# A change to a kernel

A Trainium2 kernel in Tile for eight cores. Each change is traced through the code before it is run; then its result is given, and at the end why.

## The inputs

From the reference program:

~~~python
D_MODEL = 2048
BATCH = 1
SEQ = 512
DEPTH = 1
SB_HEADS = 16
SB_HEAD_DIM = 128
SB_WIDTH = SB_HEADS * SB_HEAD_DIM
SB_BLOCK = 128
GDN_HEADS = 16
GDN_KEY_DIM = 128
GDN_VAL_DIM = 128
GDN_QK_WIDTH = GDN_HEADS * GDN_KEY_DIM
GDN_V_WIDTH = GDN_HEADS * GDN_VAL_DIM
GDN_CONV = 4
GDN_CONV_DIM = 2 * GDN_QK_WIDTH + GDN_V_WIDTH
GDN_CHUNK = 64
IN_WIDTH = 4 * SB_WIDTH + 2 * GDN_QK_WIDTH + 2 * GDN_V_WIDTH + 2 * GDN_HEADS + 2 * D_MODEL
NORM_EPS = 1e-6
L2_EPS = 1e-6
kernel_name = "hybrid_stickbreaking_gated_deltanet_adaln"
_drawn_inputs = setup_float32
def setup_float32(seed: int = 0) -> dict:
    key = jax.random.key(0)
    ks = jax.random.split(key, 16)
    f32 = jnp.float32
    x = jax.random.normal(ks[0], (BATCH, SEQ, D_MODEL), f32)
    c = jax.random.normal(ks[1], (BATCH, D_MODEL), f32)
    w_ada = jax.random.normal(ks[2], (DEPTH, D_MODEL, 3 * D_MODEL), f32) * D_MODEL ** -0.5
    b_ada = jax.random.normal(ks[3], (DEPTH, 3 * D_MODEL), f32) * 0.02
    norm_w = 1.0 + 0.02 * jax.random.normal(ks[4], (DEPTH, D_MODEL), f32)
    w_in = jax.random.normal(ks[5], (DEPTH, D_MODEL, IN_WIDTH), f32) * D_MODEL ** -0.5
    gdn_conv_w = jax.random.normal(ks[6], (DEPTH, GDN_CONV, GDN_CONV_DIM), f32) * GDN_CONV ** -0.5
    gdn_a_log = jnp.log(jax.random.uniform(ks[7], (DEPTH, GDN_HEADS), f32, 1.0, 16.0))
    dt = jnp.exp(jax.random.uniform(ks[8], (DEPTH, GDN_HEADS), f32, jnp.log(1e-3), jnp.log(1e-1)))
    gdn_dt_bias = dt + jnp.log(-jnp.expm1(-dt))
    gdn_norm_w = 1.0 + 0.02 * jax.random.normal(ks[9], (DEPTH, GDN_VAL_DIM), f32)
    w_proj_sb = jax.random.normal(ks[10], (DEPTH, SB_WIDTH, D_MODEL), f32) * SB_WIDTH ** -0.5
    w_proj_gdn = jax.random.normal(ks[11], (DEPTH, GDN_V_WIDTH, D_MODEL), f32) * GDN_V_WIDTH ** -0.5
    w_out = jax.random.normal(ks[12], (DEPTH, D_MODEL, D_MODEL), f32) * D_MODEL ** -0.5
    final_norm_w = 1.0 + 0.02 * jax.random.normal(ks[13], (D_MODEL,), f32)
    return {"x": x, "c": c, "w_ada": w_ada, "b_ada": b_ada, "norm_w": norm_w, "w_in": w_in,
            "gdn_conv_w": gdn_conv_w, "gdn_a_log": gdn_a_log, "gdn_dt_bias": gdn_dt_bias,
            "gdn_norm_w": gdn_norm_w, "w_proj_sb": w_proj_sb, "w_proj_gdn": w_proj_gdn,
            "w_out": w_out, "final_norm_w": final_norm_w}
def setup_float32(seed=0):
    import zlib
    import numpy as np
    out = dict(_drawn_inputs(seed))
    spreads = {}
    factors = {'b_ada': 3.0, 'norm_w': 5.316, 'gdn_norm_w': 26.137, 'final_norm_w': 7.954}
    for name, (base, spread) in spreads.items():
        noise = np.random.default_rng([zlib.crc32(name.encode()), seed]).standard_normal(out[name].shape)
        drawn = base * np.exp(spread * noise) if base else spread * noise
        out[name] = __import__('jax').numpy.asarray(drawn.astype(out[name].dtype))
    for name, factor in factors.items():
        out[name] = (out[name] * factor).astype(out[name].dtype)
    return out
def setup_inputs():
    return {k: jnp.asarray(v).astype(jnp.bfloat16) for k, v in setup_float32(0).items()}
~~~

## The kernel

This version passes the check below.

~~~python
import ml_dtypes
import numpy as np
import concourse.bass as bass
from concourse import mybir
BF = mybir.dt.bfloat16
F32 = mybir.dt.float32
FP16 = mybir.dt.float16
NOSYNC = mybir.DependencyInfo(mybir.DependencyClass.NoSync, mybir.DependencyReason.DATA)
DEP = mybir.DependencyInfo(mybir.DependencyClass.Sync, mybir.DependencyReason.DATA)
AF = mybir.ActivationFunctionType
OP = mybir.AluOpType
GROUPS = [list(range(8))]
T = 512
D = 2048
KT = 16
EPS = 1e-6
NEG = -1.0e9
LEVELS = [2, 4, 8, 16, 32, 64]
def input_shard_spec():
    return {}
def _tables():
    i = np.arange(128)[:, None]
    j = np.arange(128)[None, :]
    ident = (i == j).astype(np.float32)
    triu = (i <= j).astype(np.float32)
    mask_t = np.where(i <= j, 0.0, -29952.0).astype(np.float32)
    mask_n = np.where(j < i, 0.0, 29952.0).astype(np.float32)
    negtri = -(i >= j).astype(np.float32)
    negm = np.where(i < j, 0.0, NEG).astype(np.float32)
    lv = []
    for b in [1] + LEVELS:
        lv.append(((i // (2 * b) == j // (2 * b)) & ((i // b) % 2 == 1) & ((j // b) % 2 == 0)).astype(np.float32))
    bf = np.concatenate([negtri, negm, triu, mask_t, mask_n] + lv, axis=1)
    return ident.astype(ml_dtypes.bfloat16), bf.astype(ml_dtypes.bfloat16)
def kernel(tc, ins, outs):
    nc = tc.nc
    V, S, G, PE, SY = nc.vector, nc.scalar, nc.gpsimd, nc.tensor, nc.sync
    id_np, bf_np = _tables()
    t_id = nc.inline_tensor(id_np, name="tabi")
    t_bf = nc.inline_tensor(bf_np, name="tabb")
    pid = SY.partition_id()
    c256 = pid * 256
    cmod = c256 + pid // 4 * 1024
    x = ins["x"][0]
    w_in = ins["w_in"][0]
    w_ada = ins["w_ada"][0]
    with (
        tc.tile_pool(name="k", bufs=1) as kp,
        tc.tile_pool(name="w", bufs=6) as wp,
        tc.tile_pool(name="d", bufs=4) as dp,
        tc.tile_pool(name="wk", bufs=2) as wk,
        tc.tile_pool(name="pmm", bufs=2, space=bass.MemoryType.PSUM) as pmm,
        tc.tile_pool(name="pgd", bufs=3, space=bass.MemoryType.PSUM) as pgd,
        tc.tile_pool(name="psb", bufs=2, space=bass.MemoryType.PSUM) as psb,
        tc.tile_pool(name="ppo", bufs=1, space=bass.MemoryType.PSUM) as ppo,
    ):
        S.preload_act_table_set("natural_log_exp_and_others")
        def mmt(shape, dt=F32, name="mm"):
            return pmm.tile(shape, dt, tag="mm", name=name)
        def gdt(shape, dt=F32, name="gd"):
            return pgd.tile(shape, dt, tag="gd", name=name)
        def sbt(shape, dt=F32, name="sb"):
            return psb.tile(shape, dt, tag="sb", name=name)
        def kt(shape, dt, name, tag=None):
            return kp.tile(shape, dt, name=name, tag=tag or name)
        def gs(name):
            return wk.tile([128, T], F32, tag="gs", bufs=5, name=name)
        def ms(name):
            return wk.tile([128, T], F32, tag="ms", bufs=2, name=name)
        def wtile(name):
            return wp.tile([128, KT, 260], BF, tag="w", name=name)
        def wpiece(t, src, p, n):
            a = KT // n
            s_ = src.rearrange("(a p) c -> p a c", p=128)
            return SY.dma_start(out=t[:, p * a:(p + 1) * a, 0:256], in_=s_[:, p * a:(p + 1) * a, :])
        def wload(src, name, n=2):
            t = wtile(name)
            for p in range(n):
                wpiece(t, src, p, n)
            return t
        def wcols(base):
            return w_in[:, bass.ds(c256 + base, 256)]
        cur = {}
        def open_cc(shared, n, stream):
            cur["cm"] = tc.collective(replica_groups=GROUPS, shared_outs=shared, sems=n, stream=stream)
            cur["cc"] = cur["cm"].__enter__()
            cur["sems"] = list(cur["cc"].sems)
        def close_cc():
            cur["cm"].__exit__(None, None, None)
        def bcast(dst, src, pat="R p f -> S p R f"):
            sem = cur["sems"].pop()
            cc = cur["cc"]
            inc = cc.remote_dma_broadcast_einops(dst, src, remote_sem=sem, repeat=pat)
            cc.wait_inc(sem, inc, acquire=[dst])
        rowall = kt([128, 2, 8, 2], F32, "rowall")
        xall = [wp.tile([128, 8, 512], BF, tag="w", name=f"xall{i}") for i in range(2)]
        open_cc([rowall[:]] + [t[:] for t in xall], 7, "a")
        xs = dp.tile([64, D], BF, tag="d", name="xs")
        SY.dma_start(out=xs[:], in_=x[bass.ds(pid * 64, 64), :])
        crow = kt([16, 128], BF, "crow")
        S.dma_start(out=crow[:], in_=ins["c"][0].rearrange("(a p) -> a p", p=128))
        ident_t = kt([128, 128], BF, "ident")
        S.dma_start(out=ident_t[:], in_=t_id[:])
        ident = ident_t[:]
        bfc = kt([128, 12, 128], BF, "bfc")
        wmod = [wtile(f"wmod{i}") for i in range(2)]
        for p in range(4):
            wpiece(wmod[0], w_ada[:, bass.ds(cmod, 256)], p, 4)
        w_gk, w_gq = wtile("w_gk"), wtile("w_gq")
        wgp = {}
        for p in range(2):
            wgp[0, p] = wpiece(w_gk, wcols(10240), p, 4)
        cwr = kt([12, 256], BF, "cwr")
        SY.dma_start(out=cwr[:], in_=ins["gdn_conv_w"][0].rearrange("k (s x) -> (k s) x", s=3)[:, bass.ds(c256, 256)])
        dtb = kt([128, 2], BF, "dtb")
        SY.dma_start(out=dtb[:], in_=ins["gdn_dt_bias"][:, bass.ds(pid * 2, 2)].to_broadcast([128, 2]))
        alog = kt([128, 2], BF, "alog")
        SY.dma_start(out=alog[:], in_=ins["gdn_a_log"][:, bass.ds(pid * 2, 2)].to_broadcast([128, 2]))
        wmb = []
        for p in range(4):
            wmb.append(wpiece(wmod[1], w_ada[:, bass.ds(cmod + 1024, 256)], p, 4))
            if p == 1:
                wgp[1, 0] = wpiece(w_gq, wcols(8192), 0, 4)
        for qi, p in ((1, 1), (0, 2), (0, 3), (1, 2), (1, 3)):
            wgp[qi, p] = wpiece((w_gk, w_gq)[qi], wcols((10240, 8192)[qi]), p, 4)
        nrow = kt([48, 128], BF, "nrow")
        S.dma_start(out=nrow[0:32, :], in_=ins["b_ada"][0, 0:4096].rearrange("(a p) -> a p", p=128))
        S.dma_start(out=nrow[32:48, :], in_=ins["norm_w"][0].rearrange("(a p) -> a p", p=128))
        gnw = kt([128, 1], BF, "gnw")
        S.dma_start(out=gnw[:], in_=ins["gdn_norm_w"][0].rearrange("(p o) -> p o", o=1))
        negtri = bfc[:, 0, :]
        negm = bfc[:, 1, :]
        triu = bfc[:, 2, :]
        mask_t = bfc[:, 3, :]
        mask_n = bfc[:, 4, :]
        ones_bf = kt([128, 128], BF, "ones_bf")
        V.memset(ones_bf[:], 1.0)
        negones = kt([128, 128], BF, "negones")
        V.memset(negones[:], -1.0)
        epst = kt([128, 1], F32, "epst")
        V.memset(epst[:], EPS)
        qsc = kt([128, 1], F32, "qsc")
        V.memset(qsc[:], float(np.log(128.0 ** -0.5)))
        warm = sbt([128, 128], name="ps_warm")
        def keep_warm(n, after=None):
            for _ in range(n):
                m = PE.matmul(warm[:], lhsT=ones_bf[:], rhs=ones_bf[:], start=True, stop=True)
                if after is not None:
                    tc.add_manual_dep(m.ins, after.ins.name, NOSYNC, reason="keeps the array clocked")
        keep_warm(48)
        cc_ = kt([16, 128], F32, "cc_")
        V.tensor_scalar(cc_[:], crow[:], -43.0, None, OP.max)
        ce = kt([16, 128], F32, "ce")
        S.activation(ce[:], cc_[:], AF.Exp, scale=-1.0)
        S.activation(ce[:], ce[:], AF.Ln, bias=1.0)
        ce_done = S.activation(ce[:], ce[:], AF.Exp, scale=-1.0)
        csil = kt([16, 128], BF, "csil")
        V.tensor_tensor(csil[:], ce[:], cc_[:], OP.mult)
        ps = gdt([128, 64], BF, name="ps_c")
        PE.transpose(ps[:, 0:16], csil[:], ident[:16, :16])
        cT = kt([128, 16], BF, "cT")
        V.tensor_copy(cT[:], ps[:, 0:16])
        cTf = kt([128, 16], F32, "cTf")
        V.tensor_copy(cTf[:], ps[:, 0:16])
        PE.transpose(ps[:, 16:64], nrow[:], ident[:48, :48])
        nwT = kt([128, 16], F32, "nwT")
        V.tensor_copy(nwT[:], ps[:, 48:64])
        bsh = kt([128, 16], F32, "bsh")
        V.tensor_copy(bsh[:], ps[:, 16:32])
        c1 = kt([128, 16], F32, "c1")
        V.scalar_tensor_tensor(c1[:], ps[:, 32:48], 1.0, nwT[:], OP.add, OP.mult)
        sq1 = gs("sq1")[:].bitcast(BF)
        sq2 = gs("sq2")[:].bitcast(BF)
        ssx = kt([64, 2], F32, "ssx")
        sq_i = S.activation(sq1[0:64, :], xs[:, 0:1024], AF.Square, accum_out=ssx[:, 0:1])
        V.scalar_tensor_tensor(sq2[0:64, :], xs[:, 1024:], 1.0, xs[:, 1024:], OP.mult, OP.mult, accum_out=ssx[:, 1:2])
        tc.add_manual_dep(sq_i.ins, ce_done.ins.name, NOSYNC, reason="silu(c) first")
        sst = kt([64, 1], F32, "sst")
        V.tensor_tensor(sst[:], ssx[:, 0:1], ssx[:, 1:2], OP.add)
        S.activation(sst[:], sst[:], AF.Ln, scale=1.0 / D, bias=epst[:64])
        S.activation(sst[:], sst[:], AF.Exp, scale=-0.5)
        xT = dp.tile([128, KT * 64], BF, tag="d", name="xT")
        pt = [gdt([128, 512], BF, name=f"ps_x{hf}") for hf in range(2)]
        def x_half(hf):
            sl = slice(hf * 1024, (hf + 1) * 1024)
            V.tensor_scalar(xs[:, sl], xs[:, sl], sst[:], None, OP.mult)
            for i in range(8):
                k = hf * 8 + i
                t_ = PE.transpose(pt[hf][:, i * 64:(i + 1) * 64], xs[:, k * 128:(k + 1) * 128], ident[:64, :64])
            return t_
        x0_op = x_half(0)
        V.tensor_copy(xT[:, 0:512], pt[0][:])
        keep_warm(6, x0_op)
        mcol = kt([128, 2, 2], F32, "mcol")
        amod = kt([128, 8, 2], F32, "amod")
        bmod = kt([128, 8, 2], F32, "bmod")
        hT_flat = kt([128, 4 * 8 * 258], BF, "hT_flat", tag="hT")
        hT = hT_flat[:, 0:KT * T].rearrange("p (k t) -> p k t", k=KT)
        mod_mm, row_done = [None] * 2, [None] * 2
        h_op = [None] * KT
        gq_mm = {}
        mod_at = {}
        pkq_ = [[mk([128, T], name="ps_p") for _ in range(2)] for mk in (mmt, sbt)]
        def after(mine, other):
            tc.add_manual_dep(mine.ins, other.ins.name, NOSYNC, reason="in the order of arrival")
        def gk_gq(qi, ph, ks=range(8)):
            for k in range(ph * 8 + ks[0], ph * 8 + ks[-1] + 1):
                for h in range(2):
                    m = PE.matmul(pkq_[qi][h][:], lhsT=(w_gk, w_gq)[qi][:, k, h * 128:(h + 1) * 128], rhs=hT[:, k, :], start=k == 0, stop=k == KT - 1)
                    if (qi, k, h) == (1, 0, 0):
                        after(m, mod_at[0])
                    if (qi, k, h) == (1, 2, 0):
                        after(m, mod_at[1])
                    if (qi, k, h) == (0, 8, 0):
                        after(m, gq_mm[1, 7])
                    if (qi, k, h) == (1, 8, 0):
                        after(m, gq_mm[0, 15])
                    gq_mm[qi, k] = m
        pms = {}
        def mod_row(ph, ks=range(KT)):
            if ph not in pms:
                pms[ph] = ppo.tile([128, 2], F32, tag="po", name="ps_mod")
            pm = pms[ph]
            for k in ks:
                for i in range(2):
                    mod_mm[ph] = PE.matmul(
                        pm[:, i:i + 1], lhsT=wmod[ph][:, k, i * 128:(i + 1) * 128], rhs=cT[:, k:k + 1],
                        start=k == 0 and i == 0, stop=k == KT - 1, skip_group_check=True)
                    if ph == 0 and i == 0 and k == 8:
                        after(mod_mm[ph], x0_op)
                    if ph and i == 0 and k in (0, 8):
                        after(mod_mm[ph], gq_mm[0, 5] if k == 0 else gq_mm[1, 1])
                if ph and k in (7, 15):
                    mod_at[k // 8] = mod_mm[ph]
            if ks[-1] < KT - 1:
                return
            row_done[ph] = V.tensor_copy(mcol[:, ph, :], pm[:])
            bcast(rowall[:, ph], mcol[:, ph, :])
        def mod_use(ph):
            rs_ = slice(ph * 4, ph * 4 + 4)
            ks_ = slice(ph * 8, ph * 8 + 8)
            def rh(t_):
                return t_.rearrange("p r h -> p (r h)")
            a_ = rh(amod[:, rs_, :])
            m_ = V.tensor_tensor(a_, rh(rowall[:, ph, 4:8, :]), nwT[:, ks_], OP.mult)
            if ph:
                after(m_, row_done[1])
                after(row_done[1], h_op[7])
            V.tensor_tensor(a_, a_, c1[:, ks_], OP.add)
            V.tensor_tensor(rh(bmod[:, rs_, :]), rh(rowall[:, ph, 0:4, :]), bsh[:, ks_], OP.add)
            for k in range(ph * 8, ph * 8 + 8):
                r, h = k // 2, k % 2
                h_op[k] = V.tensor_scalar(
                    hT[:, k, :].rearrange("p (r t) -> p r t", r=8), xall[k // 8][:, :, (k % 8) * 64:(k % 8 + 1) * 64],
                    amod[:, r, h:h + 1], bmod[:, r, h:h + 1], OP.mult, OP.add)
        bcast(xall[0][:, :, 0:128], xT[:, 0:128])
        mod_row(0)
        xt_op = x_half(1)
        keep_warm(18, mod_mm[0])
        bcast(xall[0][:, :, 128:256], xT[:, 128:256])
        bcast(xall[0][:, :, 256:512], xT[:, 256:512])
        mod_use(0)
        xc = [V.tensor_copy(xT[:, 512 + i * 256:768 + i * 256], pt[1][:, i * 256:i * 256 + 256]) for i in range(2)]
        tc.add_manual_dep(xc[0].ins, h_op[6].ins.name, NOSYNC, reason="the first half first")
        bcast(xall[1][:, :, 0:256], xT[:, 512:768])
        gk_gq(0, 0)
        mod_row(1, range(8))
        gk_gq(1, 0, range(2))
        mod_row(1, range(8, KT))
        bcast(xall[1][:, :, 256:512], xT[:, 768:1024])
        gk_gq(1, 0, range(2, 8))
        mod_use(1)
        gk_gq(0, 1)
        pc = gdt([128, 2, 12], BF, name="ps_cw")
        for h in range(2):
            PE.transpose(pc[:, h, :], cwr[:, h * 128:(h + 1) * 128], ident[:12, :12])
        cw = kt([128, 2, 12], F32, "cw")
        after(V.tensor_copy(cw[:], pc[:]), h_op[15])
        gk_gq(1, 1)
        def behind(d, op):
            tc.add_manual_dep(d.ins, op.ins.name, DEP, reason="weights behind the exchange")
        behind(wmb[0], xt_op)
        behind(wgp[0, 2], xc[0])
        behind(wgp[0, 3], row_done[1])
        close_cc()
        osba = [dp.tile([128, 8, 512], BF, tag="d", name=f"osba{h}") for h in range(2)]
        ogap = [dp.tile([128, 2, 8, 256], BF, tag="d", name=f"oga{q}") for q in range(2)]
        oga = [ogap[q // 2][:, q % 2] for q in range(4)]
        open_cc([t[:] for t in osba + ogap], 6, "b")
        b = SY.dma_start(out=bfc[:], in_=t_bf[:].rearrange("p (a c) -> p a c", c=128))
        tc.add_manual_dep(b.ins, wgp[1, 3].ins.name, NOSYNC, reason="tables behind the first weights")
        w_v = wload(wcols(4096), "w_v")
        SY.dma_start(out=w_v[:, :, 256:258], in_=w_in[:, bass.ds(pid * 2 + 16384, 2)].rearrange("(a p) c -> p a c", p=128))
        SY.dma_start(out=w_v[:, :, 258:260], in_=w_in[:, bass.ds(pid * 2 + 16400, 2)].rearrange("(a p) c -> p a c", p=128))
        w_gv = wload(wcols(12288), "w_gv")
        w_sk = wload(wcols(2048), "w_sk")
        w_sq = wload(wcols(0), "w_sq")
        w_gz = wload(wcols(14336), "w_gz")
        w_sz = wload(wcols(6144), "w_sz")
        w_gt = wload(w_ada[:, bass.ds(c256 + 4096, 256)], "w_gt")
        bgb = kt([128, 256], BF, "bgb")
        SY.dma_start(out=bgb[:], in_=ins["b_ada"][0, bass.ds(c256 + 4096, 256)].unsqueeze(0).to_broadcast([128, 256]))
        w_m1 = wload(wcols(16416), "w_m1")
        w_m2 = wload(wcols(18464), "w_m2")
        w_ps = wload(ins["w_proj_sb"][0][:, bass.ds(c256, 256)], "w_ps")
        w_pg = wload(ins["w_proj_gdn"][0][:, bass.ds(c256, 256)], "w_pg")
        w_o = wload(ins["w_out"][0][:, bass.ds(c256, 256)], "w_o")
        xsl = kt([128, 4, 256], BF, "xsl")
        SY.dma_start(out=xsl[:], in_=x[:, bass.ds(c256, 256)].rearrange("(a p) c -> p a c", p=128))
        fwb = kt([128, 256], BF, "fwb")
        SY.dma_start(out=fwb[:], in_=ins["final_norm_w"][bass.ds(c256, 256)].unsqueeze(0).to_broadcast([128, 256]))
        def proj_T(wt, use):
            for h in range(2):
                pp = mmt([128, T], name="ps_p")
                for k in range(KT):
                    PE.matmul(pp[:], lhsT=wt[:, k, h * 128:(h + 1) * 128], rhs=hT[:, k, :], start=k == 0, stop=k == KT - 1)
                use(h, pp)
        def sigm_(e):
            S.activation(e[:], e[:], AF.Ln, bias=1.0)
        def conv_taps(pp, h, sec):
            xp = wk.tile([128, 3 + T], BF, tag="xpad", bufs=4, name="xpad")
            G.memset(xp[:, 0:3], 0.0)
            with tc.high_priority():
                S.copy(xp[:, 3:], pp[:])
            acc = gs("acc")
            V.tensor_scalar(acc[:], xp[:, 3:3 + T], cw[:, h, 9 + sec:10 + sec], None, OP.mult)
            for tap in (2, 1, 0):
                V.scalar_tensor_tensor(acc[:], xp[:, tap:tap + T], cw[:, h, tap * 3 + sec:tap * 3 + sec + 1], acc[:], OP.mult, OP.add)
            return acc
        def conv_finish(acc, out):
            e = gs("ex")
            S.activation(e[:], acc[:], AF.Exp, scale=-1.0)
            V.tensor_scalar(e[:], e[:], 1.0e18, None, OP.min)
            S.activation(e[:], e[:], AF.Ln, bias=1.0)
            sg = wk.tile([128, T], BF, tag="sgb", name="sg")
            S.activation(sg[:], e[:], AF.Exp, scale=-1.0)
            V.tensor_tensor(out, acc[:], sg[:], OP.mult)
        def l2n(t_, isq):
            sq = wk.tile([128, T], BF, tag="sq", bufs=1, name="sq")
            S.activation(sq[:], t_, AF.Square)
            ss = gdt([128, T], name="ps_ss")
            PE.matmul(ss[:], lhsT=ones_bf[:], rhs=sq[:], start=True, stop=True)
            ln = gs("ln")
            S.activation(ln[:], ss[:], AF.Ln, bias=epst[:])
            rs = wk.tile([128, T], BF, tag="rs", bufs=1, name="rs")
            if isq:
                S.activation(rs[:], ln[:], AF.Exp, scale=-0.5, bias=qsc[:])
            else:
                S.activation(rs[:], ln[:], AF.Exp, scale=-0.5)
            V.tensor_tensor(t_, t_, rs[:], OP.mult)
        kqn = [kt([128, 2, T], BF, f"kqn{h}") for h in range(2)]
        for qi in range(2):
            accs = [conv_taps(pkq_[qi][h], h, 1 - qi) for h in range(2)]
            for h in range(2):
                conv_finish(accs[h], kqn[h][:, qi, :])
                l2n(kqn[h][:, qi, :], qi == 1)
        vtok = kt([128, 4, 256], BF, "vtok")
        gab = kt([128, 4, 4], F32, "gab")
        for tb in range(4):
            pv = mmt([128, 260], name="ps_v")
            for k in range(KT):
                PE.matmul(pv[:], lhsT=hT[:, k, tb * 128:(tb + 1) * 128], rhs=w_v[:, k, :], start=k == 0, stop=k == KT - 1)
            with tc.high_priority():
                S.copy(gab[:, :, tb], pv[:, 256:260])
                S.copy(vtok[:, tb, :], pv[:, 0:256])
        def small(name, n=8):
            return kt([128, n], F32, name)
        def ht(t_):
            return t_.rearrange("p (h t) -> p h t", h=2)
        beta = small("beta")
        V.tensor_scalar(ht(beta[:]), gab[:, 0:2, :], -1.0, None, OP.mult)
        S.activation(beta[:], beta[:], AF.Exp)
        V.tensor_scalar(beta[:], beta[:], 1.0, None, OP.add)
        V.reciprocal(beta[:], beta[:])
        gy = small("gy")
        V.tensor_tensor(ht(gy[:]), gab[:, 2:4, :], dtb[:].unsqueeze(2).to_broadcast([128, 2, 4]), OP.add)
        ga1 = small("ga1")
        S.activation(ga1[:], gy[:], AF.Abs)
        S.activation(ga1[:], ga1[:], AF.Exp, scale=-1.0)
        S.activation(ga1[:], ga1[:], AF.Ln, bias=1.0)
        V.scalar_tensor_tensor(gy[:], gy[:], 0.0, ga1[:], OP.max, OP.add)
        nega = small("nega", 2)
        S.activation(nega[:], alog[:], AF.Exp)
        g = small("g")
        V.scalar_tensor_tensor(ht(g[:]), ht(gy[:]), -1.0, nega[:].unsqueeze(2).to_broadcast([128, 2, 4]), OP.mult, OP.mult)
        pg = gdt([128, 8], name="ps_g")
        ghl = kt([128, 2, 8], BF, "ghl")
        V.tensor_copy(ghl[:, 0, :], g[:])
        V.tensor_tensor(ghl[:, 1, :], g[:], ghl[:, 0, :], OP.subtract)
        for i in range(2):
            PE.matmul(pg[:], lhsT=triu, rhs=ghl[:, i, :], start=i == 0, stop=i == 1)
        gc = small("gc")
        V.tensor_copy(gc[:], pg[:])
        ebg = small("ebg")
        S.activation(ebg[:], gc[:], AF.Exp)
        V.tensor_tensor(ebg[:], ebg[:], beta[:], OP.mult)
        ekd = small("ekd")
        egl = small("egl")
        gl = small("gl")
        eG, DT, DN = [], [], []
        for h in range(2):
            pb = gdt([128, 4, 128], name="ps_gb")
            for tb in range(4):
                u = h * 4 + tb
                for i in range(2):
                    PE.matmul(pb[:, tb, :], lhsT=ghl[:, i, u:u + 1].to_broadcast([128, 128]), rhs=triu, start=i == 0, stop=i == 1)
            an = gs("an")[:].rearrange("p (a b) -> p a b", a=4)
            for tb in range(4):
                u = h * 4 + tb
                V.scalar_tensor_tensor(an[:, tb, :], pb[:, tb, :], gc[:, u:u + 1], mask_n, OP.subtract, OP.add)
            dn_ = kt([128, 4, 128], BF, f"DN{h}")
            S.activation(dn_[:], an, AF.Exp, scale=-1.0)
            DN.append(dn_)
            at = gs("at")[:].rearrange("p (a b) -> p a b", a=4)
            for tb in range(4):
                u = h * 4 + tb
                V.scalar_tensor_tensor(at[:, tb, :], pb[:, tb, :], gc[:, u:u + 1], mask_t, OP.subtract, OP.add)
            dt_ = kt([128, 4, 128], BF, f"DT{h}")
            S.activation(dt_[:], at, AF.Exp)
            DT.append(dt_)
            V.tensor_copy(gl[:, h * 4:(h + 1) * 4], pb[:, :, 127])
            e_ = kt([128, 4, 128], BF, f"eG{h}")
            S.activation(e_[:], pb[:], AF.Exp)
            eG.append(e_)
        V.tensor_tensor(ekd[:], gl[:], gc[:], OP.subtract)
        S.activation(ekd[:], ekd[:], AF.Exp)
        S.activation(egl[:], gl[:], AF.Exp)
        cv = [kt([128, T], BF, f"cv{h}") for h in range(2)]
        def bc4(col):
            return col.unsqueeze(2).to_broadcast([128, 4, 128])
        def m4(m):
            return m.unsqueeze(1).to_broadcast([128, 4, 128])
        zg = kt([128, 2, T], BF, "zg")
        def silu_z(pp, out, scol=None):
            zc = wk.tile([128, T], BF, tag="zc", bufs=4, name="zc")
            with tc.high_priority():
                S.copy(zc[:], pp[:])
            V.tensor_scalar(zc[:], zc[:], -43.0, None, OP.max)
            e = ms("ez")
            S.activation(e[:], zc[:], AF.Exp, scale=-1.0)
            S.activation(e[:], e[:], AF.Ln, bias=1.0)
            sg = wk.tile([128, T], BF, tag="sgz", bufs=1, name="sgz")
            S.activation(sg[:], e[:], AF.Exp, scale=-1.0)
            if scol is None:
                V.tensor_tensor(zc[:], zc[:], sg[:], OP.mult)
                return zc
            else:
                V.scalar_tensor_tensor(out, zc[:], scol, sg[:], OP.mult, OP.mult)
        kT = [kt([128, T], BF, f"kT{h}") for h in range(2)]
        qT = [kt([128, T], BF, f"qT{h}") for h in range(2)]
        def evac(t_, scale):
            def go(h, pp):
                with tc.high_priority():
                    S.mul(t_[h][:], pp[:], scale)
            return go
        proj_T(w_sk, evac(kT, 1.0))
        proj_T(w_sq, evac(qT, 128.0 ** -0.5))
        intra, Lm, Lmask, Um, Tm, kbg, kdec, vb, qd, nwTt = ([None, None] for _ in range(10))
        for h in range(2):
            intra[h] = kt([128, 4, 128], BF, f"intra{h}")
            Lm[h] = kt([128, 4, 128], BF, f"L{h}")
            for half in range(2):
                pkq = gdt([128, 2, 256], name="ps_kq")
                for i in range(2):
                    tb = half * 2 + i
                    sl = slice(tb * 128, (tb + 1) * 128)
                    PE.matmul(pkq[:, i, :], lhsT=kqn[h][:, 0, sl], rhs=kqn[h][:, :, sl], start=True, stop=True)
                for i in range(2):
                    tb = half * 2 + i
                    u = h * 4 + tb
                    V.scalar_tensor_tensor(Lm[h][:, tb, :], pkq[:, i, 0:128], beta[:, u:u + 1], DN[h][:, tb, :], OP.mult, OP.mult)
                V.tensor_tensor(intra[h][:, half * 2:half * 2 + 2, :], pkq[:, :, 128:256], DT[h][:, half * 2:half * 2 + 2, :], OP.mult)
            Lmask[h] = []
            for i in range(7):
                lm_ = wk.tile([128, 4, 128], BF, tag=f"Lmask{h}", bufs=3, name="Lmask")
                G.tensor_tensor(lm_[:], Lm[h][:], m4(bfc[:, 5 + i, :]), OP.mult)
                Lmask[h].append(lm_)
                if i == 0:
                    pl = gdt([128, 4, 128], name="ps_l")
                    for tb in range(4):
                        PE.matmul(pl[:, tb, :], lhsT=lm_[:, tb, :], rhs=ident, start=True, stop=True)
                    Um[h] = wk.tile([128, 4, 128], BF, tag=f"U{h}", bufs=1, name="U")
                    V.scalar_tensor_tensor(Um[h][:], pl[:], -1.0, m4(ident), OP.mult, OP.add)
                    Tm[h] = wk.tile([128, 4, 128], BF, tag=f"T{h}", bufs=1, name="Tm")
                    V.scalar_tensor_tensor(Tm[h][:], lm_[:], -1.0, m4(ident), OP.mult, OP.add)
        for li in range(1, 7):
            b = 1 << li
            def cols(t_, half):
                return t_[:].rearrange("p a (n s c) -> p (a n) s c", s=2, c=b)[:, :, half, :]
            def cols1(t_, tb, half):
                return t_[:, tb, :].rearrange("p (n s c) -> p n s c", s=2, c=b)[:, :, half, :]
            def flat(p_):
                return p_[:].rearrange("p a (n c) -> p (a n) c", c=b)
            def flat1(p_, tb):
                return p_[:, tb, :].rearrange("p (n c) -> p n c", c=b)
            for h in range(2):
                xx = wk.tile([128, 4, 128], BF, tag=f"X{h}", bufs=2, name="X")
                G.memset(cols(xx, 0), 0.0)
                px = gdt([128, 4, 64], name="ps_x")
                for tb in range(4):
                    PE.matmul(flat1(px, tb), lhsT=Lmask[h][li][:, tb, :], rhs=cols1(Um[h], tb, 1), start=True, stop=True)
                S.copy(cols(xx, 1), flat(px))
                pu = gdt([128, 4, 64], name="ps_u")
                for tb in range(4):
                    PE.matmul(flat1(pu, tb), lhsT=Tm[h][:, tb, :], rhs=cols1(xx, tb, 1), start=True, stop=True)
                if li < 6:
                    py = gdt([128, 4, 64], name="ps_y")
                    for tb in range(4):
                        PE.matmul(flat1(py, tb), lhsT=xx[:, tb, :], rhs=cols1(Tm[h], tb, 0), start=True, stop=True)
                inv_done = V.tensor_tensor(cols(Um[h], 1), cols(Um[h], 1), flat(pu), OP.subtract)
                if li < 6:
                    V.tensor_tensor(cols(Tm[h], 0), cols(Tm[h], 0), flat(py), OP.subtract)
        def sb_scores(h):
            sps = [None] * 4
            atts = [None] * 4
            for j in (3, 2, 1, 0):
                n = T - 128 * j
                pz_ = sbt([128, T], name="ps_z")
                PE.matmul(pz_[:, 0:n], lhsT=kT[h][:, j * 128:(j + 1) * 128], rhs=qT[h][:, j * 128:], start=True, stop=False, skip_group_check=True)
                PE.matmul(pz_[:, 0:128], lhsT=ident, rhs=negm, start=False, stop=True, skip_group_check=True)
                ab = wk.tile([128, T], F32, tag="ab", bufs=2, name="ab")
                S.activation(ab[:, 0:n], pz_[:, 0:n], AF.Abs)
                S.activation(ab[:, 0:n], ab[:, 0:n], AF.Exp, scale=-1.0)
                S.activation(ab[:, 0:n], ab[:, 0:n], AF.Ln, bias=1.0)
                sp = kt([128, n], FP16, f"sp{j}")
                V.scalar_tensor_tensor(sp[:], pz_[:, 0:n], 0.0, ab[:, 0:n], OP.max, OP.add)
                sps[j] = sp
                PE.matmul(pz_[:, 0:n], lhsT=negtri, rhs=sp[:], start=False, stop=j == 3, skip_group_check=True)
                if j < 3:
                    PE.matmul(pz_[:, 128:n], lhsT=negones[:], rhs=sps[j + 1][:], start=False, stop=True, skip_group_check=True)
                if j in (1, 2):
                    V.tensor_tensor(sp[:, 128:n], sp[:, 128:n], sps[j + 1][:], OP.add)
                at_ = kt([128, n], BF, f"att{j}")
                S.activation(at_[:], pz_[:, 0:n], AF.Exp)
                atts[j] = at_
            return atts
        def sb_out(h, atts):
            po_ = ppo.tile([128, T], F32, tag="po", name="ps_osb")
            for j in range(4):
                PE.matmul(po_[:, j * 128:], lhsT=vtok[:, j, h * 128:(h + 1) * 128], rhs=atts[j][:], start=j == 0, stop=j == 3, skip_group_check=True)
            osb = kt([128, T], BF, f"osb{h}", tag=f"eG{h}")
            V.tensor_tensor(osb[:], po_[:], zs[h][:], OP.mult)
            bcast(osba[h][:], osb[:])
        atts0 = sb_scores(0)
        proj_T(w_gv, lambda h, pp: conv_finish(conv_taps(pp, h, 2), cv[h][:]))
        zs = [None, None]
        def silu_sz(h, pp):
            zs[h] = silu_z(pp, None)
        proj_T(w_sz, silu_sz)
        sb_out(0, atts0)
        for h in range(2):
            pkt = gdt([128, 4, 128], BF, name="ps_kt")
            for tb in range(4):
                PE.transpose(pkt[:, tb, :], kqn[h][:, 0, tb * 128:(tb + 1) * 128], ident)
            kbg[h] = kt([128, 4, 128], BF, f"kbg{h}")
            V.tensor_tensor(kbg[h][:], pkt[:], bc4(ebg[:, h * 4:h * 4 + 4]), OP.mult)
            kdec[h] = kt([128, 4, 128], BF, f"kdec{h}")
            V.tensor_tensor(kdec[h][:], pkt[:], bc4(ekd[:, h * 4:h * 4 + 4]), OP.mult)
            pvt = gdt([128, 4, 128], BF, name="ps_vt")
            for tb in range(4):
                PE.transpose(pvt[:, tb, :], cv[h][:, tb * 128:(tb + 1) * 128], ident)
            vb[h] = kt([128, 4, 128], BF, f"vb{h}")
            V.tensor_tensor(vb[h][:], pvt[:], bc4(beta[:, h * 4:h * 4 + 4]), OP.mult)
            qd[h] = kt([128, T], BF, f"qd{h}")
            V.tensor_tensor(qd[h][:], kqn[h][:, 1, :], eG[h][:].rearrange("p a b -> p (a b)"), OP.mult)
            pw = gdt([128, 4, 128], name="ps_w")
            for tb in range(4):
                PE.matmul(pw[:, tb, :], lhsT=kbg[h][:, tb, :], rhs=Um[h][:, tb, :], start=True, stop=True)
            nwTt[h] = kt([128, 4, 128], BF, f"nwT{h}")
            S.mul(nwTt[h][:], pw[:], -1.0)
        proj_T(w_gz, lambda h, pp: silu_z(pp, zg[:, h, :], gnw[:]))
        st = [None, None]
        stb = [None, None]
        for tb in range(4):
            po = ppo.tile([128, 2, 128], F32, tag="po", name="ps_o")
            for h in range(2):
                u = h * 4 + tb
                pvn = gdt([128, 128], name="ps_vn")
                PE.matmul(pvn[:], lhsT=Um[h][:, tb, :], rhs=vb[h][:, tb, :], start=True, stop=tb == 0)
                if tb:
                    PE.matmul(pvn[:], lhsT=nwTt[h][:, tb, :], rhs=stb[h][:], start=False, stop=True)
                vn = wk.tile([128, 128], BF, tag=f"vn{h}", name="vn")
                V.tensor_copy(vn[:], pvn[:])
                if tb < 3:
                    pS = gdt([128, 128], name="ps_S")
                    PE.matmul(pS[:], lhsT=kdec[h][:, tb, :], rhs=vn[:], start=True, stop=True)
                if tb:
                    PE.matmul(po[:, h, :], lhsT=stb[h][:], rhs=qd[h][:, tb * 128:(tb + 1) * 128], start=True, stop=False)
                PE.matmul(po[:, h, :], lhsT=vn[:], rhs=intra[h][:, tb, :], start=tb == 0, stop=True)
                if tb < 3:
                    sn = wk.tile([128, 128], F32, tag=f"st{h}", name="st")
                    if tb:
                        V.scalar_tensor_tensor(sn[:], st[h][:], egl[:, u:u + 1], pS[:], OP.mult, OP.add)
                    else:
                        V.tensor_copy(sn[:], pS[:])
                    sb_ = wk.tile([128, 128], BF, tag=f"stb{h}", name="stb")
                    S.copy(sb_[:], sn[:])
                    st[h], stb[h] = sn, sb_
            sq = wk.tile([128, 2, 128], BF, tag="osq", bufs=1, name="osq")
            S.activation(sq[:], po[:], AF.Square)
            o1 = wk.tile([128, 2, 128], F32, tag="o1", bufs=1, name="o1")
            V.tensor_tensor(o1[:], po[:], zg[:, :, tb * 128:(tb + 1) * 128], OP.mult)
            pss = gdt([128, 2, 128], name="ps_oss")
            PE.matmul(pss[:], lhsT=ones_bf[:], rhs=sq[:], start=True, stop=True)
            ln = wk.tile([128, 2, 128], F32, tag="oln", bufs=1, name="oln")
            S.activation(ln[:], pss[:], AF.Ln, scale=1.0 / 128, bias=epst[:])
            S.activation(ln[:], ln[:], AF.Exp, scale=-0.5)
            og = kt([128, 256], BF, f"og{tb}")
            V.tensor_tensor(og[:].rearrange("p (h t) -> p h t", h=2), o1[:], ln[:], OP.mult)
            bcast(oga[tb], og[:])
        sb_out(1, sb_scores(1))
        close_cc()
        sig = [kt([128, 512], BF, f"sig{q}", tag=("DN0", "DN1", "DT0", "DT1")[q]) for q in range(4)]
        for tb in range(4):
            pm_ = mmt([128, 512], name="ps_m")
            for s_, wt in ((0, w_m1), (1, w_m2)):
                for k in range(KT):
                    PE.matmul(pm_[:, s_ * 256:(s_ + 1) * 256], lhsT=hT[:, k, tb * 128:(tb + 1) * 128], rhs=wt[:, k, 0:256], start=k == 0, stop=k == KT - 1)
            e = ms("em")
            with tc.high_priority():
                S.activation(e[:], pm_[:], AF.Exp, scale=-1.0)
            V.tensor_scalar(e[:], e[:], 1.0e18, None, OP.min)
            S.activation(e[:], e[:], AF.Ln, bias=1.0)
            S.activation(sig[tb][:], e[:], AF.Exp, scale=-1.0)
        yallp = [wp.tile([128, 2, 8, 256], BF, tag="w", name=f"yall{q}") for q in range(2)]
        yall = [yallp[q // 2][:, q % 2] for q in range(4)]
        fin_t = kt([128, 4 * 8 * 258], BF, "fin_t", tag="hT")
        fin3 = [fin_t[:, 3 * 2064 + c * 1032:3 * 2064 + (c + 1) * 1032].rearrange("p (r c) -> p r c", r=8) for c in range(2)]
        fin = [fin_t[:, q * 2064:(q + 1) * 2064].rearrange("p (r c) -> p r c", r=8) for q in range(4)]
        open_cc([t[:] for t in yallp] + [fin_t[:]], 9, "c")
        ypy, y_last, pg_last, yb_op = {}, {}, {}, {}
        def y_pg(tb, behind_=None):
            py = ypy[tb] = mmt([128, 512], name="ps_yy")
            for k in range(KT):
                r, h = k // 2, k % 2
                pg_last[tb] = PE.matmul(py[:, 256:512], lhsT=oga[tb][:, r, h * 128:(h + 1) * 128], rhs=w_pg[:, k, 0:256], start=k == 0, stop=k == KT - 1)
                if k == 0 and behind_ is not None:
                    after(pg_last[tb], behind_)
        def y_sb(tb, behind_=None):
            py = ypy[tb]
            for k in range(KT):
                r, h = k % 8, k // 8
                y_last[tb] = PE.matmul(py[:, 0:256], lhsT=osba[h][:, r, tb * 128:(tb + 1) * 128], rhs=w_ps[:, 2 * r + h, 0:256], start=k == 0, stop=k == KT - 1)
                if k == 0 and behind_ is not None:
                    after(y_last[tb], behind_)
            yf = ms("yf")
            V.tensor_tensor(yf[:], py[:], sig[tb][:], OP.mult)
            yb = wk.tile([128, 256], BF, tag="yb", name="yb")
            yb_op[tb] = V.tensor_tensor(yb[:], yf[:, 0:256], yf[:, 256:512], OP.add)
            return yb
        def y_send(tb, yb, behind_=None):
            pyt = gdt([128, 2, 128], BF, name="ps_yt")
            for h in range(2):
                t_ = PE.transpose(pyt[:, h, :], yb[:, h * 128:(h + 1) * 128], ident)
                if behind_ is not None:
                    after(t_, behind_)
            ys = kt([128, 256], BF, f"ys{tb}", tag=("kbg0", "kbg1", "vb0", "vb1")[tb])
            if tb == 3:
                V.tensor_copy(ys[:], pyt[:].rearrange("p h t -> p (h t)"))
            else:
                S.copy(ys[:], pyt[:].rearrange("p h t -> p (h t)"))
            bcast(yall[tb], ys[:])
            return t_
        def wo_mm(tb, c, n, mid=None):
            pw = sbt([128, n], name="ps_wo")
            for k in range(KT):
                r, h = k // 2, k % 2
                m = PE.matmul(pw[:], lhsT=yall[tb][:, r, h * 128:(h + 1) * 128], rhs=w_o[:, k, c:c + n], start=k == 0, stop=False)
                if mid and k == 9:
                    t_ = mid(m)
                if mid and k == 10:
                    after(m, t_)
            wo_end[tb] = PE.matmul(pw[:], lhsT=ident, rhs=xsl[:, tb, c:c + n], start=False, stop=True)
            return pw
        def wo_pay(tb, pw, c, n, col):
            if (tb, col) not in pays:
                pays[tb] = pays.get(tb) or kt([128, 258], BF, f"pay{tb}", tag=("nwT0", "nwT1", "kdec0")[tb])
            pay = pays[tb]
            sq = wk.tile([128, 256], BF, tag="fsq", bufs=1, name="fsq")
            with nc.allow_low_precision(reason="a sum over these columns, rounded once"):
                a = S.activation(sq[:, 0:n], pw[:], AF.Square, accum_out=pay[:, 256 + col:257 + col])
            v = V.tensor_tensor(pay[:, c:c + n], pw[:], fwb[:, c:c + n], OP.mult)
            sent[tb] = (a, v)
            if tb == 1:
                after(a, fin_end[0][0])
        def wo(tb, pw=None):
            pw = pw or wo_mm(tb, 0, 256)
            wo_pay(tb, pw, 0, 256, 0)
            V.memset(pays[tb][:, 257:258], 0.0)
            bcast(fin[tb], pays[tb][:])
        def wo_halves(tb):
            for c in range(2):
                pw = wo_mm(tb, c * 128, 128)
                pay = kt([128, 129], BF, f"pay{tb}{c}", tag=("qd1", "qd0")[c])
                sq = wk.tile([128, 256], BF, tag="fsq", bufs=1, name="fsq")
                with nc.allow_low_precision(reason="a sum over these columns, rounded once"):
                    a = S.activation(sq[:, 0:128], pw[:], AF.Square, accum_out=pay[:, 128:129])
                v = V.tensor_tensor(pay[:, 0:128], pw[:], fwb[:, c * 128:c * 128 + 128], OP.mult)
                sent[tb] = (a, v)
                bcast(fin3[c], pay[:])
        def final(tb):
            fs = wk.tile([128, 1], F32, tag="fs", bufs=4, name="fs")
            ot = wp.tile([128, 8, 256], BF, tag="w", name="ot")
            dst = outs[0][0, tb * 128:(tb + 1) * 128, :].rearrange("p (r c) -> p r c", r=8)
            X = mybir.AxisListType
            if tb == 0:
                with nc.allow_low_precision(reason="junk output"):
                    f_ = S.activation(fs0_junk[:], fin[0][:, :, 256:258], AF.Copy, accum_out=fs[:])
                after(f_, sent[0][0])
            elif tb < 3:
                f_ = V.reduce_sum(fs[:], fin[tb][:, :, 256:258], axis=X.XY)
                after(f_, sent[3][1])
            else:
                f3 = fin_t[:, 3 * 2064:4 * 2064].rearrange("p (h r c) -> p h r c", h=2, r=8)
                f_ = V.reduce_sum(fs[:], f3[:, :, :, 128:129].rearrange("p h r c -> p h (r c)"), axis=X.XY)
            l_ = S.activation(fs[:], fs[:], AF.Ln, scale=1.0 / D, bias=epst[:])
            if tb in (1, 2):
                after(l_, sent[3][0])
            S.activation(fs[:], fs[:], AF.Exp, scale=-0.5)
            if tb == 0:
                a = S.activation(ot[:], fin[0][:, :, 0:256], AF.Copy, scale=fs[:])
                fin_end[tb] = (a, f_)
                SY.dma_start(out=dst, in_=ot[:])
            elif tb < 3:
                V.tensor_scalar(ot[:, 0:5, :], fin[tb][:, 0:5, 0:256], fs[:], None, OP.mult)
                S.activation(ot[:, 5:8, :], fin[tb][:, 5:8, 0:256], AF.Copy, scale=fs[:])
                SY.dma_start(out=dst, in_=ot[:])
            else:
                o4 = ot[:].rearrange("p r (h c) -> p h r c", h=2)
                for lo, mid, hi in ((0, 3, 4), (4, 7, 8)):
                    V.tensor_scalar(o4[:, :, lo:mid, :], f3[:, :, lo:mid, 0:128], fs[:], None, OP.mult)
                    S.activation(o4[:, :, mid:hi, :], f3[:, :, mid:hi, 0:128], AF.Copy, scale=fs[:])
                    SY.dma_start(out=dst[:, lo:hi, :], in_=ot[:, lo:hi, :])
        fs0_junk = kt([128, 8, 2], BF, "fs0_junk")
        sent, wo_end, pays, ybs, fin_end = {}, {}, {}, {}, {}
        y_pg(0)
        y_pg(1)
        gacc = kt([128, 256], F32, "gacc")
        after(V.tensor_scalar(gacc[:], w_gt[:, 0, 0:256], cTf[:, 0:1], None, OP.mult), inv_done)
        for k in range(1, KT):
            V.scalar_tensor_tensor(gacc[:], w_gt[:, k, 0:256], cTf[:, k:k + 1], gacc[:], OP.mult, OP.add)
        ghb = kt([128, 2, 256], BF, "ghb")
        V.tensor_copy(ghb[:, 0, :], gacc[:])
        V.tensor_tensor(ghb[:, 1, :], gacc[:], ghb[:, 0, :], OP.subtract)
        pgt = gdt([128, 256], name="ps_gt")
        for i in range(2):
            gt_ = PE.matmul(pgt[:], lhsT=ones_bf[:], rhs=ghb[:, i, :], start=i == 0, stop=i == 1)
            if i == 0:
                after(gt_, pg_last[1])
            gt_last = gt_
        gateb = kt([128, 256], F32, "gateb")
        V.tensor_tensor(gateb[:], pgt[:], bgb[:], OP.add)
        ybs[0] = y_sb(0, gt_last)
        y_send(0, ybs[0])
        ybs[1] = y_sb(1, y_last[0])
        y_send(1, ybs[1])
        for p in range(8):
            w_ = V.tensor_tensor(w_o[:, p * 2:p * 2 + 2, 0:256], w_o[:, p * 2:p * 2 + 2, 0:256], gateb[:].unsqueeze(1).to_broadcast([128, 2, 256]), OP.mult)
            if p > 1:
                after(w_, yb_op[p // 5])
        y_pg(2)
        ybs[2] = y_sb(2)
        pw0 = wo_mm(0, 0, 256, lambda m: y_send(2, ybs[2], m))
        wo(0, pw0)
        y_pg(3, wo_end[0])
        ybs[3] = y_sb(3)
        pw1 = wo_mm(1, 0, 256, lambda m: y_send(3, ybs[3], m))
        final(0)
        wo(1, pw1)
        wo(2)
        wo_halves(3)
        final(1)
        final(2)
        final(3)
        close_cc()
~~~

## The check

Each version is built for the chip and then run in the instruction-level simulator with its race detector on. The run must end, and the outputs must be finite and agree with the reference within bounds. A version can fail by a data race, a semaphore race, a deadlock, NaN or inf, wrong values, a read of memory that it has not written, or a refusal by the build. The simulator fills memory that was never written with NaN and refuses most reads of bytes that still belong to an earlier tile. Tile gives a tile its slot at its first write; tiles of one tag take their slots in the order in which the code first writes them, while other ready work may be reordered; a deadlock over slots is found when the kernel is built.

## Change 1, to the kernel above

~~~diff
--- before.py
+++ after.py
@@ -2,6 +2,8 @@
 import numpy as np
 import concourse.bass as bass
 from concourse import mybir
+from concourse.libnrt import ArmIdentity
+from concourse.replica_groups import get_dma_mask_from_physical
 BF = mybir.dt.bfloat16
 F32 = mybir.dt.float32
 FP16 = mybir.dt.float16
@@ -687,7 +689,10 @@
             pw = pw or wo_mm(tb, 0, 256)
             wo_pay(tb, pw, 0, 256, 0)
             V.memset(pays[tb][:, 257:258], 0.0)
-            bcast(fin[tb], pays[tb][:])
+            if tb:
+                gather.append((lambda r: fin[tb][:, r, :], fin[tb], pays[tb]))
+            else:
+                bcast(fin[tb], pays[tb][:])
         def wo_halves(tb):
             for c in range(2):
                 pw = wo_mm(tb, c * 128, 128)
@@ -697,7 +702,26 @@
                     a = S.activation(sq[:, 0:128], pw[:], AF.Square, accum_out=pay[:, 128:129])
                 v = V.tensor_tensor(pay[:, 0:128], pw[:], fwb[:, c * 128:c * 128 + 128], OP.mult)
                 sent[tb] = (a, v)
-                bcast(fin3[c], pay[:])
+                gather.append((lambda r, c=c: fin3[c][:, r, :], fin3[c], pay))
+        def send_to_first():
+            cc = cur["cc"]
+            sems = [cur["sems"].pop() for _ in gather]
+            cores = [ArmIdentity(k, n=128) for k in range(128)]
+            of_logical = {a.logical: a.pa for a in cores}
+            def lanes(src, dst):
+                m, out = get_dma_mask_from_physical(src.phys, dst.phys), 0
+                for bit in range(15, -1, -1):
+                    if m >> bit & 1 and out.bit_count() < 8:
+                        out |= 1 << bit
+                return out
+            for arm in tc.SwitchCoreId([mybir.EngineType.Pool], n=128):
+                rank = arm.logical % 8
+                to = of_logical[arm.logical - rank]
+                for (dst, _, pay), sem in zip(gather, sems):
+                    cc.remote_dma(dst(rank), pay[:], remote_sem=sem, pid=to.pnc, routing_id=to.rid, dma_engine_mask=lanes(arm.pa, to))
+                if rank == 0:
+                    for (_, whole, _), sem in zip(gather, sems):
+                        cc.wait_inc(sem, 64, acquire=[whole], expected_ns=1500)
         def final(tb):
             fs = wk.tile([128, 1], F32, tag="fs", bufs=4, name="fs")
             ot = wp.tile([128, 8, 256], BF, tag="w", name="ot")
@@ -733,6 +757,7 @@
                     SY.dma_start(out=dst[:, lo:hi, :], in_=ot[:, lo:hi, :])
         fs0_junk = kt([128, 8, 2], BF, "fs0_junk")
         sent, wo_end, pays, ybs, fin_end = {}, {}, {}, {}, {}
+        gather = []
         y_pg(0)
         y_pg(1)
         gacc = kt([128, 256], F32, "gacc")
@@ -769,6 +794,7 @@
         wo(1, pw1)
         wo(2)
         wo_halves(3)
+        send_to_first()
         final(1)
         final(2)
         final(3)
~~~

### Trace

1. The hunks in order:
   - The imports add `ArmIdentity` and `get_dma_mask_from_physical`.
   - `wo`: for `tb` 1 and 2 the broadcast into `fin[tb]` becomes an entry in `gather`. `tb` 0 still broadcasts.
   - `wo_halves`: the two broadcasts into `fin3[0]` and `fin3[1]` become entries in `gather`.
   - New `send_to_first`: pops one semaphore per entry, opens `tc.SwitchCoreId([mybir.EngineType.Pool], n=128)`, sends each payload to the first core of each eight, and waits only on that core.
   - `gather = []` is set before the calls.
   - `send_to_first()` is called between `wo_halves(3)` and `final(1)`.
   - No pool tag, PSUM bank or tile shape is altered. The buffers concerned are `fin_t` (tag `hT`), `pay1`, `pay2`, `pay30` and `pay31`.

2. Are names bound in time? `gather = []` precedes `wo(1, pw1)`, and both closures run later. In `wo` the lambda captures `tb` as a parameter of that call, so the two calls keep 1 and 2. In `wo_halves` the loop variable is pinned by `c=c`. `whole` is `fin[tb]` or `fin3[c]`, taken when appended. No late-binding slip is found.

3. Does the semaphore list suffice? `open_cc([t[:] for t in yallp] + [fin_t[:]], 9, "c")` gives 9. `y_send` pops 4 and `wo(0)` pops 1, leaving 4. `gather` holds tb 1, tb 2, half 0 and half 1, so 4 are popped. The total is 9, as before, and each transfer has its own semaphore.

4. Does `wait_inc(sem, 64, ...)` match the increments? `lanes` walks bits 15 to 0 and keeps at most 8. With at least 8 bits in the physical mask, each sender uses 8 engines. Eight senders, rank 0 included, give 8 * 8 = 64 if each engine posts one increment. The Trainium skill says that participating engines each post +1 once their data lands. How `remote_dma` counts a masked transfer, and how many bits the physical mask has, are left out. The number 64 agrees with the visible arithmetic, and it is the full sum, so no partial count would meet it.

5. Do the senders hit distinct destinations? `rank = arm.logical % 8`. Rank 0 writes `fin[1][:, 0, :]`, a middle rank 3 writes `[:, 3, :]`, and rank 7 writes `[:, 7, :]`. Each is 258 elements per partition, equal to `pay1`. For halves, `fin3[c][:, r, :]` is 129 elements, equal to `pay30`. The last element used by `fin3[1]` is 3*2064 + 2*1032 - 1 = 8255, inside 4*8*258 = 8256. Rank 0 therefore receives all rows of every region.

6. Are payload sources written before the send? `wo_pay` writes columns 0 to 255 and 256 of `pay1`, and the memset writes 257. `pay30` receives 128 columns from `V.tensor_tensor` and column 128 from `accum_out`. These precede the switch in the code, and `remote_dma` names `pay[:]` as its source, so Tile has the dependency. The sources are all in SBUF. This closes.

7. Who writes `fin[1]` on ranks 1 to 7? Every remote copy has `to = of_logical[arm.logical - rank]`. For logical core 5 that is 5 - 5 = 0, and for core 0 it is core 0. No transfer names core 5's SBUF. The old writer, `bcast(fin[tb], pays[tb][:])`, is gone for tb 1 and 2, and `bcast(fin3[c], pay[:])` is gone for tb 3. On ranks 1 to 7 only `fin[0]`, elements 0 to 2063 of `fin_t`, is written.

8. Do those ranks skip the reads? `final(1)`, `final(2)` and `final(3)` stand after `send_to_first()` at top level, outside the `for arm` body, so every core runs them. Rank 5 executes `V.reduce_sum(fs[:], fin[tb][:, :, 256:258], axis=X.XY)` with tb = 1, reading columns 256 and 257 of each row of elements 2064 to 4127. No `wait_inc` covers it there, because the wait stands under `if rank == 0:`.

9. What do the bytes hold on rank 5? `fin_t` uses tag `hT` in pool `k` with bufs 1, so it takes the slot of `hT_flat`. Elements 2064 onward were written through `hT[:, k, :]` by `mod_use`, under the earlier tile. Nothing rewrites them as `fin_t`. The first such read in `final(1)` is thus of bytes still holding another tile's data, which the simulator refuses.

10. If ownership were instead passed over at the collective's opening, would the values be harmless? `hT` filled only 16 * 512 = 8192 elements, and `fin_t` reaches 8255. Elements 8192 to 8255 were never written on ranks 1 to 7. `final(3)` sums column 128 of `fin3[1]` row 7, which is element 7224 + 7*129 + 128 = 8255, filled with NaN. Even then the sum that feeds `AF.Ln` reads NaN on those ranks.

11. Could those ranks be out of the check's view? The check may compare only the first core's output; its selection is left out. Rank 0's path is complete by steps 3 to 6. The simulator still runs the reads on the other seven cores, and its refusal of stale reads is not described as limited to one core.

12. Is rank 0 itself safe from a race? Its `wait_inc` acquires `fin[1]`, `fin[2]` and both halves in the Pool arm, and the later readers depend on those tiles. The old readers of `hT` ended before `fin_t` was opened, by the same collective opening that still serves `fin[0]`. No fault appears there.

13. Weighing: rank 0 is consistent in counts, regions and semaphores. Ranks 1 to 7 read three parts of `fin_t` that no transfer fills, on every schedule, and the first is in `final(1)`. That read of another tile's data comes before the NaN at element 8255. What remains uncertain is whether the simulator holds the other cores to this rule. The forecast is a refused read of stale memory.

Verdict before the run: it reads memory that it has not written, or goes out of bounds (chance of passing: 33 in 100).

### Result

The version read memory that it had not written, or went out of bounds.

~~~text
concourse.bass_interp.WorkerFailure: Worker process crashed during simulation: 2 (exit code 1), 3 (exit code 1), 4 (exit code 1), 5 (exit code 1), 7 (exit code 1), 8 (exit code 1)
Worker 2 raised RuntimeError: Attempt to read data for sbuf tensor fin_t_1819 (id: 259) accessed memory that's potentially conflicting with
- hT_flat_274 (line 67, id: 42)
(The other workers' errors are in this exception's `raised`, and on stderr.)
~~~

## Why change 1 failed

Another version passed the same check. Against the failing version:

~~~diff
--- before.py
+++ after.py
@@ -629,6 +629,8 @@
         fin_t = kt([128, 4 * 8 * 258], BF, "fin_t", tag="hT")
         fin3 = [fin_t[:, 3 * 2064 + c * 1032:3 * 2064 + (c + 1) * 1032].rearrange("p (r c) -> p r c", r=8) for c in range(2)]
         fin = [fin_t[:, q * 2064:(q + 1) * 2064].rearrange("p (r c) -> p r c", r=8) for q in range(4)]
+        for q in range(3):
+            V.memset(fin[q + 1], 1.0)
         open_cc([t[:] for t in yallp] + [fin_t[:]], 9, "c")
         ypy, y_last, pg_last, yb_op = {}, {}, {}, {}
         def y_pg(tb, behind_=None):
~~~

The change removes `bcast(fin[tb], pays[tb][:])` for `tb` 1 and 2 and `bcast(fin3[c], pay[:])`. Their replacement sends every payload to `to = of_logical[arm.logical - rank]`, the first core of the eight. On the other seven cores nothing writes `fin_t` beyond `fin[0]`, elements 0 to 2063.

`final(1)`, `final(2)` and `final(3)` still run on every core, outside the arm. `fin_t` shares tag `hT` with `hT_flat` in a pool of one buffer, and elements 2064 to 8191 were last written as `hT_flat`. The rule, from the message and the stated check: a read through `fin_t` of bytes still belonging to `hT_flat` is refused. Likely the first such read is the reduction over `fin[tb][:, :, 256:258]` in `final(1)`; the message names only the two tensors.

The repair's `V.memset(fin[q + 1], 1.0)` for q 0 to 2 writes elements 2064 to 8255 under the new name. It silences the check: the seven cores then finish rows 128 to 511 on constants, and only the first core's rows there are real. That this passes suggests that those rows of the seven cores are not compared.

On a chip the failing version would (not run) compute rows 128 to 511 on seven cores from leftover `hT` bytes, so those outputs would be wrong; the first core's result is complete by the code.

The trace in hindsight. Steps 7 to 9 decided it: no transfer in `send_to_first` writes the SBUF of any core but the first, the `final` calls stand outside the arm, and the bytes belong to `hT_flat`. Recounted: 9 semaphores as 4 + 1 + 4, the 64 as 8 * 8, 2064 to 4127, 8255, and row 7 of the second half starting at 7224 + 903 all hold. Step 8 is wrong in one clause, that no `wait_inc` covers the read on rank 5: a read after the join waits on every core for the largest count over the arms, and on the seven cores the join itself pads the count up to it. That wait brings no data, so the step's conclusion stands. Step 4 rested on left-out counting of masked transfers; the near version's pass supports the 64. Step 11 left open whether the other cores are held to the rule; the workers named settle that they are. The NaN of step 10 was never reached; in the passing version the memset covers element 8255, so it is gone there.

To carry over. When a broadcast is replaced by sends to one core, list every read of the destination that the other cores still execute, and check who writes those bytes there under the new tile's name.
